# A change to a kernel

A Trainium2 kernel in raw Bass. Each change is traced through the code before it is run; then its result is given, and at the end why.

## The inputs

From the reference program:

~~~python
D_MODEL = 1024
BATCH = 1
SEQ = 1024
DEPTH = 1
DEC_BATCH = 8
DEC_SEQ = 8
PAST_LEN = 1024
PAGE_SIZE = 128
HEAD_DIM = 64
RWKV_HEADS = 4
RWKV_W = RWKV_HEADS * HEAD_DIM
W_LORA = 32
A_LORA = 32
G_LORA = 64
RWKV_PROJ = 3 * RWKV_W + W_LORA + A_LORA + G_LORA
GN_EPS = 64e-5
GMLP_GROUPS = 4
GMLP_W = GMLP_GROUPS * HEAD_DIM
CHUNK = 128
LN_EPS = 1e-5
SB_HEADS = 8
SB_W = SB_HEADS * HEAD_DIM
Q_BLOCK = 128
SB_BIAS_INIT = -6.0
D_MIX = RWKV_W + GMLP_W + SB_W
P_TOTAL = RWKV_PROJ + 2 * GMLP_W + 3 * SB_W
N_GROUPS = 4
EXPERTS_PER_GROUP = 4
N_EXPERTS = N_GROUPS * EXPERTS_PER_GROUP
TOP_K = 2
D_EXPERT = 256
N_MOD = 6
RMS_EPS = 1e-6
kernel_name = "hymba_rwkv7_gmlp_stickbreak_hmoe_step"
~~~

The reference program's inputs, by name, type and shape:

~~~text
x_prompt: float32 [1, 1024, 1024]
x_sample: float32 [8, 8, 1024]
cache_k: float32 [1, 80, 128, 8, 64]
cache_v: float32 [1, 80, 128, 8, 64]
page_table: int32 [8, 8]
state_rwkv: float32 [1, 8, 4, 64, 64]
state_rwkv_shift: float32 [1, 8, 896]
c_prompt: float32 [1, 1024]
c_sample: float32 [8, 1024]
norm1_g: float32 [1, 1024]
norm2_g: float32 [1, 1024]
w_mod: float32 [1, 1024, 6144]
b_mod: float32 [1, 6144]
w_in: float32 [1, 1024, 2944]
rwkv_mu: float32 [1, 896]
rwkv_w0: float32 [1, 256]
rwkv_w_up: float32 [1, 32, 256]
rwkv_a0: float32 [1, 256]
rwkv_a_up: float32 [1, 32, 256]
rwkv_g_up: float32 [1, 64, 256]
rwkv_k_k: float32 [1, 256]
rwkv_k_a: float32 [1, 256]
rwkv_r_k: float32 [1, 4, 64]
rwkv_ln_g: float32 [1, 256]
rwkv_ln_b: float32 [1, 256]
gmlp_ln_g: float32 [1, 256]
gmlp_ln_b: float32 [1, 256]
gmlp_ws: float32 [1, 4, 128, 128]
gmlp_bs: float32 [1, 4, 128]
sb_bias: float32 [1, 8]
w_out: float32 [1, 1024, 1024]
router_g_w: float32 [1, 1024, 4]
router_g_b: float32 [1, 4]
router_e_w: float32 [1, 1024, 16]
router_e_b: float32 [1, 16]
exp_wg: float32 [1, 16, 1024, 256]
exp_wu: float32 [1, 16, 1024, 256]
exp_wd: float32 [1, 16, 256, 1024]
final_g: float32 [1024]
~~~

## The kernel

This version passes the check below. Parts that the changes do not touch are left out, as marked.

~~~python
from contextlib import ExitStack
import numpy as np
import concourse.bass as bass
from concourse import mybir
F32 = mybir.dt.float32
I32 = mybir.dt.int32
U32 = mybir.dt.uint32
ALU = mybir.AluOpType
ACT = mybir.ActivationFunctionType
AXX = mybir.AxisListType.X
P = 128
D = 1024
KT = D // P
SEQ, SB, ST = 1024, 8, 8
NS = SB * ST
TOK = SEQ + NS
NT = SEQ // P
# ... lines 18 to 22 left out
GW, GG = 256, 4
SBW, SH = 512, 8
# ... lines 25 to 27 left out
NE, DE, NGR = 16, 256, 4
UNIT = 64
EU = -(-((2 * TOK + NE * (UNIT - 1)) // UNIT) // 2) * 2
# ... lines 31 to 60 left out
def wait_apart(eng, sem, value, passed):
    eng.wait_ge(sem, value)
    eng.sem_inc(passed, 1)
def out_banks(keep, u):
    at = (0, 5)[u]
    return keep["banks"][:, at:at + 2, :].rearrange("p b c -> p (b c)")
def out_product(nc, keep, n, half, ks):
    m, lo = rows_of(n), half * 512
    for k in ks:
        last = nc.tensor.matmul(out_banks(keep, n % 2)[0:m, lo:lo + 512], keep["mT"][:, k, n * P:n * P + m],
                                keep["w_out"][:, k, lo:lo + 512], start=(k == 0), stop=(k == KT - 1), skip_group_check=True)
    return last
class Phase:
# ... lines 74 to 83 left out
    def sb(self, name, shape, dt=F32):
        return self.ctx.enter_context(self.nc.sbuf_tensor(f"{self.name}_{name}", shape, dt))
    def ps(self, name, shape, dt=F32):
        return self.ctx.enter_context(self.nc.psum_tensor(f"{self.name}_{name}", shape, dt))
    def sem(self, name):
        self.semaphores.append(self.nc.alloc_semaphore(name=f"{self.name}_{name}"))
        return self.semaphores[-1]
def bc(ap, axis, n):
    return ap.unsqueeze(axis).to_broadcast([*ap.shape[:axis], n, *ap.shape[axis:]])
# ... lines 93 to 98 left out
        for at, half in enumerate((0, HD)):
# ... lines 100 to 116 left out
def rows_of(n):
    return NS if isinstance(n, int) and n == NT else P
# ... lines 119 to 124 left out
def front(nc, T, keep):
    hT, v_sb, v_g, R, c_T, ident = (keep[x_] for x_ in ("hT", "v_sb", "v_g", "R", "c_T", "ident"))
    MR, RING, QUADS = SB + 1, 4, P // MOD_M
    w_view = T["w_mod"].rearrange("(k p) n -> p k n", p=P)
    columns = T["w_in"].rearrange("(k p) n -> p k n", p=P)
    x_tiles = T["x_prompt"].rearrange("(n p) d -> n p d", p=P)
    wv = keep["mT"][:, :, 0:GW + SBW]
    BY_DVE = 5
    with Phase(nc, "fr") as ph:
# ... lines 134 to 141 left out
        gain_T, shift_T = ph.sb("gain_T", [P, KT, MR]), ph.sb("shift_T", [P, KT, MR])
        ss, ms, rt, rstd = (ph.sb(x_, [P, NT + 1]) for x_ in ("ss", "ms", "rt", "rstd"))
        ps_c, ps_mod = ph.ps("ps_c", [P, KT + 1, MR]), ph.ps("ps_mod", [P, MOD_COLS])
# ... lines 145 to 155 stand in the diff
            return big[:, n % 2, :].rearrange("p (k t) -> p k t", k=KT)
        with nc.Block() as block:
            @block.sync
            def _(sp):
                sp.dma_start(c_in[0:SB, :], T["c_sample"]).then_inc(s["c_loaded"], 16)
                sp.dma_start(c_in[SB:MR, :], T["c_prompt"]).then_inc(s["c_loaded"], 16)
                sp.dma_start(g_rows[:, :], T["norm1_g"].rearrange("a (k p) -> (a k) p", p=P)).then_inc(s["c_loaded"], 16)
                sp.dma_start(bias[:, :], T["b_mod"][:, 0:QUADS * MOD_COLS]).then_inc(s["bias_loaded"], 16)
                def load_x(n):
                    sp.dma_start(x_of(n), T["x_sample"] if n == NT else x_tiles[n, :, :]).then_inc(x_loaded[n], 16)
                load_x(0)
                for k in range(KT):
                    load_x(k + 1)
                    if k >= RING:
# ... lines 170 to 176 stand in the diff
                                 columns[:, x_ * KT // 2:(x_ + 1) * KT // 2, OG:OG + GW]).then_inc(keep["w_u_loaded"], 16)
                sp.wait_ge(s["vs_kept"], NT + 1)
                sp.dma_start(T["v_prompt"].rearrange("(n p) c -> p n c", p=P), v_sb[:, 0:NT, :]).then_inc(keep["v_stored"], 16)
                sp.dma_start(T["v_sample"], v_sb[0:NS, NT, :]).then_inc(keep["v_stored"], 16)
            @block.gpsimd
            def _(pool):
                build(pool)
                h_s = hT[:, :, SEQ:TOK].rearrange("p k (b t) -> p k b t", b=SB)
                pool.wait_ge(s["h_kept"], NT + 1)
                pool.wait_ge(s["mod_ready"], 2)
                for k in range(KT):
                    last = nc.gpsimd.tensor_tensor(h_s[:, k, :, :], h_s[:, k, :, :], bc(gain_T[:, k, 0:SB], 2, ST), ALU.mult)
                last.then_inc(s["s_scaled"], 1)
                pool.wait_ge(s["s_scaled"], 1)
                for k in range(KT):
                    last = nc.gpsimd.tensor_tensor(h_s[:, k, :, :], h_s[:, k, :, :], bc(shift_T[:, k, 0:SB], 2, ST), ALU.add)
                last.then_inc(s["s_ready"], 1)
            @block.scalar
            def _(act):
# ... lines 196 to 210 left out
                act.wait_ge(s["h_kept"], NT + 1)
                act.wait_ge(s["mod_ready"], 2)
                for half in range(2):
                    for k in range(BY_DVE, KT):
                        at = slice(half * 512, half * 512 + 512)
                        nc.scalar.activation(hT[:, k, at], hT[:, k, at], ACT.Identity, scale=gain_T[:, k, SB:MR],
# ... lines 217 to 223 stand in the diff
                pe.wait_ge(built, 10)
                pe.wait_ge(s["silu_done"], 1)
# ... lines 226 to 232 left out
                def turn(n):
                    m = rows_of(n)
                    pe.wait_ge(s["scaled"], n + 1)
                    if n >= 2:
                        pe.wait_ge(s["h_kept"], n - 1)
                    for k in range(KT):
                        last = nc.tensor.transpose(ps_h(n)[:, k, 0:m], x_of(n)[:, k * P:(k + 1) * P], ident[0:m, 0:m])
                    last.then_inc(s["turned"], 1)
                def modulate(k):
# ... lines 242 to 245 left out
                    last.then_inc(s["mod_step"], 1)
# ... lines 247 to 250 left out
                    modulate(k)
                pe.wait_ge(s["rows_kept"], 1)
# ... lines 253 to 274 stand in the diff
                dve.wait_ge(s["cT_zeroed"], 1)
                dve.wait_ge(s["c_turned"], 1)
                nc.vector.tensor_copy(c_T[:, :, 0:MR], ps_c[:, 0:KT, :]).then_inc(s["cT_ready"], 1)
                nc.vector.tensor_copy(g_T[:, :], ps_c[:, KT, 0:KT]).then_inc(s["cT_ready"], 1)
                def norm(n):
                    m = rows_of(n)
                    at = slice(n, n + 1)
# ... lines 282 to 287 left out
                def keep_h(n):
                    m = rows_of(n)
                    dve.wait_ge(s["turned"], n + 1)
                    nc.vector.tensor_copy(hT[:, :, n * P:n * P + m], ps_h(n)[:, :, 0:m]).then_inc(s["h_kept"], 1)
# ... lines 292 to 297 left out
                nc.vector.tensor_copy(rows[:, :], ps_mod[:, :]).then_inc(s["rows_kept"], 1)
# ... lines 299 to 319 left out
                    nc.vector.tensor_copy(v_sb[0:m, n, :], big[0:m, n % 2, 512:1024]).then_inc(s["vs_kept"], 1)
# ... lines 321 to 325 left out
def chunk_masks(nc, pool, keep, built):
    masks, own, I2, ident = (keep[x_] for x_ in ("masks", "own", "I2", "ident"))
    count = [0]
    def step(ins):
        count[0] += 1
        ins.then_inc(built, 1)
        pool.wait_ge(built, count[0])
    def select(ap, op, base, pattern, mult):
        step(nc.gpsimd.affine_select(out=ap, in_=ap, compare_op=op, fill=0.0, base=base, pattern=pattern,
                                     channel_multiplier=mult))
# ... lines 336 to 348 left out
def rwkv_project(nc, T, keep, mod_rows):
    hT, R, B, ends, gates = (keep[x_] for x_ in ("hT", "R", "B", "ends", "rwkv_g"))
    mT, c_T, head_ones, ident, last_rows = (keep[x_] for x_ in ("mT", "c_T", "head_ones", "ident", "last_rows"))
# ... lines 352 to 361 left out
    for at in ((2, 0), (2, 1), (6, 1), (6, 2)):
        mods_at.pop(at)
    for at in ((3, 2), (4, 2), (5, 2), (5, 0), (4, 1)):
# ... lines 365 to 372 left out
    with Phase(nc, "rp") as ph:
# ... lines 374 to 403 left out
        with nc.Block() as block:
            @block.sync
            def _(sp):
                def load(n):
# ... lines 408 to 461 left out
            def _(pool):
                chunk_masks(nc, pool, keep, s["masks_built"])
# ... lines 464 to 639 left out
            def _(dve):
                V = nc.vector
                count = [0]
                def step(ins):
                    count[0] += 1
                    ins.then_inc(s["did"], 1)
                    dve.wait_ge(s["did"], count[0])
# ... lines 647 to 671 left out
                def done(f, what):
# ... lines 673 to 682 left out
                    V.scalar_tensor_tensor(B[:, 0, f, :], t_x, -1.0, B[:, 0, f, :], ALU.mult, ALU.mult).then_inc(s["did"], 1)
# ... lines 684 to 697 left out
                    V.tensor_tensor(r, r, t_l[f], ALU.mult).then_inc(s["did"], 1)
                    V.tensor_copy(ends[:, f, 0:NC], t_l[f][:, C - 1:SEQ:C]).then_inc(s["did"], 1)
                    V.tensor_copy(ends[:, f, NC:], t_l[f][:, SEQ + ST - 1::ST]).then_inc(s["did"], 1)
# ... lines 701 to 735 left out
def rwkv_chunks(nc, T, keep):
    gates = keep["rwkv_g"]
    R, B, mT, ends = keep["R"], keep["B"], keep["mT"], keep["ends"]
# ... lines 739 to 742 left out
    L_, N_ = 0, 1
# ... lines 744 to 749 left out
    with Phase(nc, "rc") as ph:
        RING = 3
# ... lines 752 to 757 left out
        X, W = ph.sb("X", [P, 2, 4, C]), ph.sb("W", [P, 2, 4, C])
# ... lines 759 to 780 left out
        with nc.Block() as block:
# ... lines 782 to 804 left out
            def _(pe):
# ... lines 806 to 863 left out
                def square(n, k):
                    L, N = pw[:, (k - 1) % RING, L_, :, :], pw[:, (k - 1) % RING, N_, :, :]
# ... lines 866 to 1123 left out
                    def step(i, ins):
                        ins.then_inc(g["normed"], 1)
                        dve.wait_ge(g["normed"], STEPS_OF_NORM * n + i)
# ... lines 1127 to 1246 left out
    hT, mT, v_g, ident = keep["hT"], keep["mT"], keep["v_g"], keep["ident"]
# ... lines 1248 to 1264 left out
        def groups(t, part, size=None):
# ... lines 1266 to 1288 left out
            def _(pool):
                nc.gpsimd.memset(ws_s[:, :, :], 0.0).then_inc(zeroed, 1)
                pool.wait_ge(loaded, 16 * (3 + 2 * GG + SB))
                nc.gpsimd.affine_select(out=ws[:, :, :], in_=ws[:, :, :], compare_op=ALU.is_ge, fill=0.0, base=0,
                                        pattern=[[0, GG], [-1, P]], channel_multiplier=1).then_inc(masked, 1)
                nc.gpsimd.affine_select(out=ws_s[:, :, :], in_=ws_s[:, :, :], compare_op=ALU.is_ge, fill=0.0, base=0,
                                        pattern=[[0, GG], [-1, NS]], channel_multiplier=1).then_inc(masked, 1)
# ... lines 1296 to 1326 left out
            def _(act):
                for rows, tiles, _, _ in parts:
                    nc.scalar.activation(v_g[rows, tiles, :], v_g[rows, tiles, :], ACT.Gelu_apprx_tanh).then_inc(gelus, 1)
                for i, (rows, _, n, _) in enumerate(parts):
                    act.wait_ge(did, LN_STEPS // 2 * i + 6)
                    nc.scalar.activation(st[2][rows, i, 0:n], st[1][rows, i, 0:n], ACT.Sqrt).then_inc(rooted, 1)
                for f, ps in enumerate((ps_u, ps_u1)):
                    act.wait_ge(u_done, f + 1)
                    nc.scalar.activation(mT[:, 2 + f, :], ps[:, 0:TOK], ACT.Gelu_apprx_tanh).then_inc(u_kept, 1)
                act.wait_ge(turned, 1)
                nc.scalar.activation(wsT[:, :, :].rearrange("p g t -> p (g t)"), ps_s[:, :], ACT.Copy).then_inc(turned_kept, 1)
                nc.scalar.activation(ws_sT[:, :, :].rearrange("p g t -> p (g t)"), ps_u[0:NS, 0:GG * NS],
                                     ACT.Copy).then_inc(turned_kept, 1)
# ... lines 1340 to 1342 left out
                def step(ins):
                    count[0] += 1
                    ins.then_inc(did, 1)
                    dve.wait_ge(did, count[0])
# ... lines 1347 to 1375 left out
def attention(nc, T, keep):
    hT, mT, v_sb, v_new, qs, ks = (keep[x_] for x_ in ("hT", "mT", "v_sb", "v_new", "qs", "ks"))
    ident, neg_from = keep["ident"], keep["neg_from"]
    w_view = T["w_in"].rearrange("(k p) n -> p k n", p=P)
    WT, TT = 512, 512 // P
    THIRDS = ((0, 363), (363, 726), (726, TOK))
    steps = []
    for run in range(SEQ // WT):
        tiles = list(range(TT * run + TT - 1, -1, -1))
        lows = [max(0, s - TT * run) * P for s in tiles]
        for s, lo, before in zip(tiles, lows, [WT, *lows]):
# ... lines 1387 to 1393 left out
    with Phase(nc, "at") as ph:
# ... lines 1395 to 1420 left out
        with nc.Block() as block:
# ... lines 1422 to 1514 left out
                def values(j, i):
                    run, s, lo, _, first, final = steps[i]
                    if diagonal(2 * i):
                        pe.wait_ge(g["a_masked"], j * n_diag + diag_before[2 * i + 2])
                    pe.wait_ge(g["a_done"], j * NB + 2 * i + 2)
                    if first:
                        pe.wait_ge(g["k_tok_kept"], TOK_PARTS * (j + 1))
                        if j or run:
                            pe.wait_ge(g["run_kept"], j * NR + run)
                    for h, rows in enumerate(HALVES):
                        at = j * P + h * HD
                        nc.tensor.matmul(ps_o[rows, lo:WT], v_sb[:, s, at:at + HD], A[:, (2 * i + h) % BUF, lo:WT],
                                         start=first, stop=final, skip_group_check=True).then_inc(g["av_done"], 1)
# ... lines 1528 to 1556 left out
            def _(act):
# ... lines 1558 to 1580 left out
                for j in range(PAIRS):
                    lo = THIRDS[2][0]
                    for x_, scale in enumerate((HD ** -0.5, 1.0)):
                        for c in range(3):
                            act.wait_ge(g["proj_done"], 6 * j + 3 * x_ + c + 1)
                            hi = min(THIRDS[c][1], SEQ)
# ... lines 1587 to 1601 left out
            def _(dve):
# ... lines 1603 to 1617 left out
                def carry(j, i):
                    _, _, _, before, first, _ = steps[i]
# ... lines 1620 to 1647 left out
def sampled_attention(nc, T, keep):
    mT, v_new, qs, ks = keep["mT"], keep["v_new"], keep["qs"], keep["ks"]
# ... lines 1650 to 1656 left out
    with Phase(nc, "sa") as ph:
# ... lines 1658 to 1681 left out
        flat = lambda ap: ap.rearrange("p f b c -> p (f b c)")
        row = lambda ap: ap.rearrange("p n c -> p (n c)")
        with nc.Block() as block:
            @block.sync
            def _(sp):
                sp.dma_start(bias[:, :], T["sb_bias"].to_broadcast([P, SH])).then_inc(g["bias_loaded"], 16)
                def load_values(b, u, pages):
                    wait_apart(sp, g["values_done"], b + 1, g["passed"])
                    load_pages(sp, T["cache_v"], v[:, u, :, :], pages, v_loaded[u])
                def load(b, u):
                    wait_apart(sp, g["turned"], b * NPAGE + NPAGE, g["passed"])
                    pages = pages_of(sp, table, b)
                    load_pages(sp, T["cache_k"], k[:, u, :, :], pages, k_loaded[u])
                    load_values(b, u, pages)
                for b in range(2):
                    load_values(b, b, pages_of(sp, table, b))
                with sp.Fori(1, SB // 2) as i:
                    for u in range(2):
                        load(i * 2 + u, u)
            @block.gpsimd
            def _(pool):
                nc.gpsimd.memset(mask[:, :, :], 1.0).then_inc(g["masked"], 1)
                pool.wait_ge(g["masked"], 1)
                nc.gpsimd.affine_select(out=mask[:, :, :], in_=mask[:, :, :], compare_op=ALU.is_gt, fill=0.0, base=0,
                                        pattern=[[ST, SB], [1, ST]], channel_multiplier=-1).then_inc(g["masked"], 1)
                pool.wait_ge(g["masked"], 2)
                nc.gpsimd.affine_select(out=mask[:, :, :], in_=mask[:, :, :], compare_op=ALU.is_ge, fill=0.0, base=0,
                                        pattern=[[-ST, SB], [0, ST]], channel_multiplier=1).then_inc(g["masked"], 1)
                def stage(b, u, r):
                    wait_apart(pool, g["rows_done"], 2 * b + 2, g["stage_passed"])
                    for x_ in range(2):
                        rows = slice(x_ * HD, x_ * HD + HD)
                        nc.gpsimd.tensor_copy(q_seq[rows, u, :, x_ * ST:x_ * ST + ST], qs[rows, :, bass.ds(b * ST, ST)]).then_inc(g["q_staged"], 1)
                pool.wait_ge(g["masked"], 3)
                pool.wait_ge(g["q_ready"], 3)
                each(pool, SB, stage)
            @block.tensor
            def _(pe):
                pe.sem_inc(g["turned"], 2 * NPAGE)
# ... lines 1721 to 1771 left out
                def values(b, u, r):
                    pe.wait_ge(v_loaded[u], r * (16 * NPAGE) + 16 * NPAGE)
                    pe.wait_ge(g["rows_kept"], b + 1)
                    pe.wait_ge(g["a_done"], b + 3)
                    for n in range(NPAGE):
                        for f in range(FT):
                            last = nc.tensor.matmul(ps_y[group(f, TWO), 0:P], A[:, u, n, f * TWO:(f + 1) * TWO], v[:, u, n, f * P:(f + 1) * P],
                                                    start=(n == 0), stop=(n == NPAGE - 1))
                    last.then_inc(g["values_done"], 1)
# ... lines 1781 to 1859 left out
            def _(dve):
                count = [0]
                def step(ins, sem="did"):
                    if sem == "did":
                        count[0] += 1
                    ins.then_inc(g[sem], 1)
                    if sem == "did":
                        dve.wait_ge(g["did"], count[0])
                dve.sem_inc(g["a_in_done"], 2)
                dve.sem_inc(g["y_kept"], 2)
                dve.sem_inc(g["rows_kept"], 1)
# ... lines 1871 to 1925 left out
                    nc.vector.tensor_copy(y_rows[:, :], ps_y[:, 0:P]).then_inc(g["rows_kept"], 1)
# ... lines 1927 to 1954 left out
def out_project(nc, T, keep, mod_rows, h2_rows):
    mT, x1, logits, ident = keep["mT"], keep["x1"], keep["logits"], keep["ident"]
    NL = NGR + NE
    with Phase(nc, "op") as ph:
# ... lines 1959 to 1966 left out
        gated, squares, h2 = (ph.sb(x_, [P, 2, D]) for x_ in ("gated", "squares", "h2"))
# ... lines 1968 to 1974 left out
        stored = keep["h2_stored"]
        x_loaded = [ph.sem(f"x_loaded{x_}") for x_ in range(2)]
        with nc.Block() as block:
# ... lines 1978 to 1998 left out
            def _(pool):
                nc.gpsimd.memset(wr[:, :, :], 0.0).then_inc(s["padded"], 1)
                for what, dst in ((2, gate), (4, gain), (3, shift)):
                    load_mod_sampled(pool, dst["s"], mod_rows, what, s["mod_s_loaded"])
# ... lines 2003 to 2039 left out
                    nc.tensor.matmul(ps_l[0:m, 0:NL], by_group[:, 0:m], add_groups[:, 0:NL], start=True, stop=True).then_inc(s["routed"], 1)
# ... lines 2041 to 2095 left out
            def _(dve):
# ... lines 2097 to 2100 left out
                dve.sem_inc(s["routed"], 1)
# ... lines 2102 to 2113 left out
                def norm(n, u, r):
# ... lines 2115 to 2143 left out
                    dve.wait_ge(stored[u], r * 16 + 16)
# ... lines 2145 to 2148 left out
                def keep_logits(n, u, r):
                    m = rows_of(n)
                    dve.wait_ge(s["routed"], n + 2)
                    nc.vector.tensor_tensor(logits[0:m, bass.ds(n, 1), :].squeeze(1), ps_l[0:m, 0:NL], br[0:m, :],
                                            ALU.add).then_inc(s["logits_kept"], 1)
                ahead(dve, NT + 1, norm, keep_logits)
def experts(nc, T, keep, mod_rows, h2_rows, slot_rows):
    logits, slots, gates, neg_ones = keep["logits"], keep["slots"], keep["gates"], keep["neg_ones"]
    ident, unit_expert = keep["ident"], keep["expert"]
    N, EG = NT + 1, NE // NGR
# ... lines 2159 to 2165 stand in the diff
        return eng.value_load(unit_expert[0:1, EU:EU + 1], min_val=(2 * TOK // UNIT + 1) // 2 - 1, max_val=ROUNDS - 1)
    def unit_of(u, r, last):
        return r + last + 1 if u else r
    def rounds(eng, last, first, body):
        with eng.Fori(first, ROUNDS - 1) as r:
            with eng.If(last > r):
                body(r)
    with Phase(nc, "ex") as ph:
        low_first = ph.sb("low_first", [P, EG])
        before = ph.sb("before", [P, P])
        experts_before = ph.sb("experts_before", [P, NE, NE])
        starts, tiles_at, rows_at = ph.sb("starts", [P, MAX_TILES]), ph.sb("tiles_at", [P, EU]), ph.sb("rows_at", [P, UNIT])
        token_i, token_f = ph.sb("token_i", [P, N], I32), ph.sb("token_f", [P, N])
# ... lines 2179 to 2186 left out
        tiles, first = ph.sb("tiles", [P, NE]), ph.sb("first", [P, NE])
        cmp1, cmp2, cmp3 = ph.sb("cmp1", [P, NE, MAX_TILES]), ph.sb("cmp2", [P, NE, NE]), ph.sb("cmp3", [P, EU, NE])
        slot_f, expert_f = ph.sb("slot_f", [P, N * 2]), ph.sb("expert_f", [P, EU + 1])
        slot_i, part_i = ph.sb("slot_i", [P, N * 2], I32), ph.sb("part_i", [P, 2, N * 2], I32)
        part_f = ph.sb("part_f", [P, 2, N * 2])
        unit_token, row_hot = ph.sb("unit_token", [P, N * 2, EU]), ph.sb("row_hot", [P, N * 2, UNIT])
        used, cmp4 = ph.sb("used", [P, 1]), ph.sb("cmp4", [P, EU // 2 - 1])
        iota_i, iota_j, iota_r = ph.sb("iota_i", [P, EU], I32), ph.sb("iota_j", [P, MAX_TILES], I32), ph.sb("iota_r", [P, UNIT], I32)
        flat = lambda t, size: t[:, :, :].rearrange("p k t -> p (k t)")[:, 0:size]
        w1 = flat(keep["mT"], 4 * KT * DE).rearrange("p (u x k f) -> p u x k f", u=2, x=2, k=KT)
        wd = flat(keep["hT"], 2 * FK * D).rearrange("p (u k d) -> p u k d", u=2, k=FK)
        token, here = ph.sb("token", [P, EU], U32), ph.sb("here", [P, 1], U32)
        x, xt = ph.sb("x", [P, D]), ph.sb("xt", [P, KT, P])
        hid, hid_T = ph.sb("hid", [P, 2, DE]), ph.sb("hid_T", [P, FK, UNIT])
        y, zeros = ph.sb("y", [P, 2, D // 2]), ph.sb("zeros", [P, D])
        zeros_ready, zeros_stored = ph.sem("zeros_ready"), ph.sem("zeros_stored")
        ps_x, ps_g = ph.ps("ps_x", [P, KT, P]), ph.ps("ps_g", [P, 2, 2 * DE])
        ps_h, ps_y = ph.ps("ps_h", [P, FK, P]), ph.ps("ps_y", [P, 2, D // 2])
        ps_before, ps_total = (ps_y[:, x_, 0:NE * N * 2].rearrange("p (e n) -> p e n", e=NE) for x_ in range(2))
# ... lines 2206 to 2215 stand in the diff
                last = last_round(sp)
                def expert_of(unit):
                    return sp.value_load(unit_expert[0:1, bass.ds(unit, 1)], min_val=0, max_val=NE - 1)
                def unless_held(u, r, load, skip):
                    e = expert_of(unit_of(u, r, last))
                    if isinstance(r, int) and r == 0:
                        load(e)
                        return
                    with sp.If(e != expert_of(unit_of(u, r, last) - 1)):
                        load(e)
# ... lines 2226 to 2237 stand in the diff
                                     ).then_inc(wd_loaded[u], 16)
                    wait_apart(sp, s["down_done"], r * 2 + u + 1, s["passed"])
                    unless_held(u, r, load, lambda: sp.sem_inc(wd_loaded[u], 16))
# ... lines 2241 to 2259 left out
            def _(pool):
# ... lines 2261 to 2278 left out
                pool.wait_ge(s["tokens_kept"], 1)
                def gather(r):
                    wait_apart(pool, s["turned"], r + 1, s["x_free"])
                    for u, rows in enumerate(HALVES):
                        nc.gpsimd.tensor_copy(here[rows, :], token[rows, bass.ds(unit_of(u, r, last), 1)]).then_inc(s["here"], 1)
                    wait_apart(pool, s["here"], r * 2 + 2, s["x_free"])
                    nc.gpsimd.indirect_dma_start(x[:, :], None, h2_rows, bass.IndirectOffsetOnAxis(
                        ap=here[:, 0:1], axis=0)).then_inc(s["gathered"], 16)
                gather(0)
                nc.gpsimd.memset(zeros[:, :], 0.0).then_inc(zeros_ready, 1)
# ... lines 2289 to 2302 stand in the diff
                            final = nc.tensor.matmul(ps_tokens[rows], row_hot[0:m, at, :], unit_token[0:m, at, :], start=(at == 0),
                                                    stop=(at == 2 * N - 1), skip_group_check=True)
# ... lines 2305 to 2310 stand in the diff
                    pe.wait_ge(s["gathered"], r * 16 + 16)
                    wait_apart(pe, s["x_kept"], r + 1, s["turn_passed"])
                    for k in range(KT):
                        final = nc.tensor.transpose(ps_x[:, k, :], x[:, :].rearrange("t (p k) -> t k p", k=KT)[:, k, :], ident[:, :])
                    final.then_inc(s["turned"], 1)
                def gate_up(i, u, r):
                    pe.wait_ge(w1_loaded[u], r * 32 + 32)
                    pe.wait_ge(s["x_kept"], r + 2)
# ... lines 2319 to 2326 stand in the diff
                    pe.wait_ge(s["upped"], i + 3)
                    pe.wait_ge(s["hid_kept"], i + 1)
                    for k in range(FK):
                        final = nc.tensor.transpose(ps_h[:, k, :], hid[:, u, :].rearrange("t (p k) -> t k p", k=FK)[:, k, :], ident[:, :])
                    final.then_inc(s["hid_turned"], 1)
                def down(i, u, r):
                    pe.wait_ge(wd_loaded[u], r * 16 + 16)
                    pe.wait_ge(s["hid_kept"], i + 2)
                    pe.wait_ge(s["y_kept"], i + 1)
                    for k in range(FK):
                        for x_, rows in enumerate(HALVES):
                            final = nc.tensor.matmul(ps_y[rows, u, :], hid_T[:, k, :], wd[:, u, k, x_ * (D // 2):(x_ + 1) * (D // 2)],
                                                    start=(k == 0), stop=(k == FK - 1))
                    final.then_inc(s["down_done"], 1)
# ... lines 2341 to 2362 left out
                act.sem_inc(s["y_kept"], 2)
                act.sem_inc(s["gated"], 2)
# ... lines 2365 to 2390 left out
            def _(dve):
                count = [0]
                def step(ins):
                    count[0] += 1
                    ins.then_inc(did, 1)
                    dve.wait_ge(did, count[0])
# ... lines 2397 to 2435 left out
                step(V.tensor_copy(tiles_at[:, :], iota_i[:, :]))
                step(V.tensor_copy(rows_at[:, :], iota_r[:, :]))
                step(V.tensor_copy(token_f[:, :], token_i[:, :]))
# ... lines 2439 to 2441 left out
                                          counts[:, :, :].rearrange("p e n -> p (e n)"), 0.0, ALU.mult, ALU.add))
                step(V.tensor_tensor(cmp1[:, :, :], bc(run[:, :, 2 * N], 2, MAX_TILES), bc(starts[:, :], 1, NE), ALU.is_gt))
# ... lines 2444 to 2476 stand in the diff
                dve.sem_inc(s["x_kept"], 1)
                dve.sem_inc(s["upped"], 2)
                dve.sem_inc(s["hid_kept"], 1)
                dve.sem_inc(s["hid_turned"], 2)
                def keep_x(r):
                    dve.wait_ge(s["turned"], r + 2)
                    dve.wait_ge(s["gu_done"], r * 2 + 2)
                    nc.vector.tensor_copy(xt[:, :, :], ps_x[:, :, :]).then_inc(s["x_kept"], 1)
                def up(i, u):
                    dve.wait_ge(s["gu_done"], i + 3)
                    dve.wait_ge(s["hid_turned"], i + 1)
                    nc.vector.tensor_copy(hid[UNIT:P, u, :], ps_g[UNIT:P, u, 0:DE]).then_inc(s["upped"], 1)
                def keep_hidden(i):
                    dve.wait_ge(s["hid_turned"], i + 3)
                    dve.wait_ge(s["down_done"], i + 2)
                    nc.vector.tensor_copy(hid_T[:, :, :], ps_h[:, :, 0:UNIT]).then_inc(s["half_kept"], 1)
                    dve.wait_ge(s["half_kept"], i + 1)
                    nc.vector.tensor_tensor(hid_T[:, :, :], hid_T[:, :, :], ps_h[:, :, UNIT:P], ALU.mult).then_inc(s["hid_kept"], 1)
# ... lines 2495 to 2498 left out
                def both(r):
                    keep_x(r + 1)
                    keep_hidden(r * 2 + 1)
                    up(r * 2 + 2, 0)
                    keep_hidden(r * 2 + 2)
# ... lines 2504 to 2516 stand in the diff
        ss, ms, rt, rstd = (ph.sb(x_, [P, NT + 1]) for x_ in ("ss", "ms", "rt", "rstd"))
# ... lines 2518 to 2534 stand in the diff
                    m = rows_of(n)
                    sp.wait_ge(s["y_done"], n + 1)
                    out = T["y_sample"] if m == NS else y_tiles[n, :, :]
                    sp.dma_start(out, y[0:m, n % 2, :]).then_inc(stored[n % 2], 16)
                for u in range(2):
                    sp.wait_ge(stored[u], 16 * len(range(u, NT + 1, 2)))
            @block.tensor
            def _(pe):
                for n in range(NT + 1):
                    m = rows_of(n)
                    pe.wait_ge(gathered[n], 32)
                    pe.wait_ge(s["weighted"], 2 * n + 2)
                    if n >= 4:
                        pe.wait_ge(s["mixed"], n - 3)
                    for half in range(2):
                        at = slice(half * (D // 2), (half + 1) * (D // 2))
                        for c in range(2):
                            last = nc.tensor.matmul(ps[0:m, n % 4, at], diag[0:m, n % 4, c, 0:m], rows_at(n)[0:m, c, at],
                                                    start=(c == 0), stop=(c == 1))
                    last.then_inc(s["added"], 1)
# ... lines 2555 to 2609 left out
def build(nc, T, scratch):
    keep = {}
    mod_rows = scratch("mod_rows", [SB + 1, 6 * D])
    h2_rows, slot_rows = scratch("h2_rows", [TOK, D]), scratch("slot_rows", [EU * UNIT, D])
    with Phase(nc, "all") as whole:
        for name in ("ident", "head_ones", "neg_from", "neg_ones"):
            keep[name] = whole.sb(name, [P, P])
        keep["mT"], keep["hT"] = whole.sb("mT", [P, KT, TOK]), whole.sb("hT", [P, KT, TOK])
# ... lines 2618 to 2622 left out
        with Phase(nc, "rwkv") as rw:
# ... lines 2624 to 2627 left out
            with Phase(nc, "kv") as kv:
                keep["v_new"] = kv.sb("v_new", [NS, SBW])
                keep["qs"] = kv.sb("qs", [P, SH // 2, NS])
                keep["ks"] = kv.sb("ks", [P, SH // 2, NS])
# ... lines 2632 to 2634 left out
                with Phase(nc, "mix") as mix:
# ... lines 2636 to 2639 left out
                    keep["w_u_loaded"], keep["at_w_loaded"], keep["shift_stored"] = (mix.sem(x_) for x_ in ("w_u_loaded", "at_w_loaded", "shift_stored"))
                    front(nc, T, keep)
                    keep["rp_w"], keep["rp_w_loaded"] = mix.sb("rp_w", [P, 2, KT, P]), [mix.sem(f"rp_w_loaded{u}") for u in range(2)]
# ... lines 2643 to 2649 left out
        keep["x1"] = whole.sb("x1", [P, NT + 1, D])
        keep["logits"] = whole.sb("logits", [P, NT + 1, NGR + NE])
        keep["slots"] = whole.sb("slots", [P, 2 * (NT + 1)], U32)
        keep["gates"] = whole.sb("gates", [P, NT + 1, 2])
        keep["expert"] = whole.sb("expert", [P, EU + 1], I32)
        keep["gate2"] = {"p": whole.sb("gate2_p", [P, D]), "s": whole.sb("gate2_s", [NS, D])}
# ... lines 2656 to 2661 stand in the diff
          'c_sample', 'norm1_g', 'norm2_g', 'w_mod', 'b_mod', 'w_in', 'rwkv_mu', 'rwkv_w0', 'rwkv_w_up', 'rwkv_a0',
          'rwkv_a_up', 'rwkv_g_up', 'rwkv_k_k', 'rwkv_k_a', 'rwkv_r_k', 'rwkv_ln_g', 'rwkv_ln_b', 'gmlp_ln_g',
          'gmlp_ln_b', 'gmlp_ws', 'gmlp_bs', 'sb_bias', 'w_out', 'router_g_w', 'router_g_b', 'router_e_w',
          'router_e_b', 'exp_wg', 'exp_wu', 'exp_wd', 'final_g']
SHAPES = {'x_prompt': (SEQ, D), 'x_sample': (NS, D), 'cache_k': (80, PAGE, SBW), 'cache_v': (80, PAGE, SBW),
# ... lines 2667 to 2669 left out
          'gmlp_bs': (GG, P), 'router_g_w': (D, 4), 'router_e_w': (D, NE), 'exp_wg': (NE, D, DE),
          'exp_wu': (NE, D, DE), 'exp_wd': (NE, DE, D)}
# ... lines 2672 to 2678 left out
    arrays, T = {}, {}
# ... lines 2680 to 2683 left out
        T[name] = nc.dram_tensor(f"in_{name}", a.shape, mybir.dt.from_np(a.dtype), kind="ExternalInput").ap()
    for name, shape, _ in OUTPUTS:
        T[name] = nc.dram_tensor(f"out_{name}", shape, F32, kind="ExternalOutput").ap()
# ... lines 2687 to 2697 left out
~~~

## The check

Each version is built for the chip and then run in the instruction-level simulator with its race detector on. The run must end, and the outputs must be finite and agree with the reference within bounds. A version can fail by a data race, a semaphore race, a deadlock, NaN or inf, wrong values, a read of memory that it has not written, or a refusal by the build. The simulator fills memory that was never written with NaN and refuses most reads of bytes that still belong to an earlier tile.

## Change 1, to the kernel above

~~~diff
--- before.py
+++ after.py
@@ -145,11 +145,11 @@
         ps_T, big = ph.ps("ps_T", [P, MOD_COLS // P, QUADS, MOD_M]), ph.ps("big", [P, 2, 1024])
         build, built = constants(nc, ph, keep)
         names = ("c_loaded bias_loaded silu_done c_turned cT_zeroed cT_ready sq_done ms_done rt_done rstd_done scaled turned "
-                 "h_kept mod_step rows_kept mod_turned mod_ready h_by_dve h_by_act s_scaled s_ready v_done vg_kept vs_kept")
+                 "h_kept mod_step rows_kept mod_turned mod_ready h_by_dve h_by_act s_scaled s_ready g_done v_done vg_kept vs_kept")
         s = {x_: ph.sem(x_) for x_ in names.split()}
         x_loaded = [ph.sem(f"x_loaded{n}") for n in range(NT + 1)]
         w_loaded = [ph.sem(f"w_loaded{u}") for u in range(RING)]
-        wv_loaded = ph.sem("wv_loaded")
+        wv_loaded = [ph.sem(f"wv_loaded{x_}") for x_ in range(2)]
         def x_of(n):
             return R[0:rows_of(n), n, 0:D] if n < RF else x_own[0:rows_of(n), n - RF, :]
         def ps_h(n):
@@ -170,7 +170,7 @@
                         sp.wait_ge(s["mod_step"], k - RING + 1)
                     sp.dma_start(w[k % RING], w_view[:, k, 0:QUADS * MOD_COLS]).then_inc(w_loaded[k % RING], 16)
                 for lo, hi, at in ((0, GW, OG + GW), (GW, GW + SBW, OQ + 2 * SBW)):
-                    sp.dma_start(wv[:, :, lo:hi], columns[:, :, at:at + hi - lo]).then_inc(wv_loaded, 16)
+                    sp.dma_start(wv[:, :, lo:hi], columns[:, :, at:at + hi - lo]).then_inc(wv_loaded[lo > 0], 16)
                 sp.wait_ge(s["turned"], 2)
                 for x_ in range(2):
                     sp.dma_start(R[:, x_, 0:KT // 2 * GW].rearrange("p (k c) -> p k c", c=GW),
@@ -217,7 +217,7 @@
                                              bias=shift_T[:, k, SB:MR]).then_inc(s["h_by_act"], 1)
                 for n in range(NT + 1):
                     m = rows_of(n)
-                    act.wait_ge(s["v_done"], n + 1)
+                    act.wait_ge(s["g_done"], n + 1)
                     nc.scalar.activation(v_g[0:m, n, :], big[0:m, n % 2, 0:GW], ACT.Copy).then_inc(s["vg_kept"], 1)
             @block.tensor
             def _(pe):
@@ -253,22 +253,25 @@
                 for c in range(MOD_COLS // P):
                     last = nc.tensor.transpose(ps_T[:, c, :, :].rearrange("p j m -> p (j m)"), rows[:, c * P:(c + 1) * P], ident[:, :])
                 last.then_inc(s["mod_turned"], 1)
-                pe.wait_ge(wv_loaded, 32)
+                def values(n, col, lo, hi, kept, done):
+                    m = rows_of(n)
+                    if n >= 2:
+                        pe.wait_ge(kept, n - 1)
+                    for k in range(KT):
+                        last = nc.tensor.matmul(big[0:m, n % 2, col:col + hi - lo], hT[:, k, n * P:n * P + m], wv[:, k, lo:hi],
+                                                start=(k == 0), stop=(k == KT - 1))
+                    last.then_inc(done, 1)
+                pe.wait_ge(wv_loaded[0], 16)
                 for n in range(NT + 1):
-                    m = rows_of(n)
                     if n == NT:
                         pe.wait_ge(s["s_ready"], 1)
                     elif n % (NT // 2) == 0:
                         pe.wait_ge(s["h_by_dve"], (n // (NT // 2) + 1) * BY_DVE)
                         pe.wait_ge(s["h_by_act"], (n // (NT // 2) + 1) * (KT - BY_DVE))
-                    if n >= 2:
-                        pe.wait_ge(s["vg_kept"], n - 1)
-                        pe.wait_ge(s["vs_kept"], n - 1)
-                    for col, lo, hi in ((0, 0, GW), (512, GW, GW + SBW)):
-                        for k in range(KT):
-                            last = nc.tensor.matmul(big[0:m, n % 2, col:col + hi - lo], hT[:, k, n * P:n * P + m], wv[:, k, lo:hi],
-                                                    start=(k == 0), stop=(k == KT - 1))
-                    last.then_inc(s["v_done"], 1)
+                    values(n, 0, 0, GW, s["vg_kept"], s["g_done"])
+                pe.wait_ge(wv_loaded[1], 16)
+                for n in range(NT + 1):
+                    values(n, 512, GW, GW + SBW, s["vs_kept"], s["v_done"])
             @block.vector
             def _(dve):
                 nc.vector.memset(c_T[:, :, :], 0.0).then_inc(s["cT_zeroed"], 1)
@@ -2159,7 +2162,8 @@
     MAX_TILES = -(-TOK // UNIT)
     FK, ROUNDS = DE // P, EU // 2
     HALVES = [slice(0, UNIT), slice(UNIT, P)]
-    PICKED, PLACED, HOT, EXPERT = 34, 54, 61, 68
+    PICKED, EXPERT, PLACED, HOT = 34, 54, 60, (66, 69)
+    SHARES = ((0, 5), (5, N))
     LOG_UNIT = UNIT.bit_length() - 1
     def last_round(eng):
         eng.wait_ge(keep["routed"], 1)
@@ -2206,10 +2210,10 @@
         ps_tokens = ps_h[:, :, :].rearrange("p k c -> p (k c)")[:, 0:EU]
         built, did, exped, counted, tabled = (ph.sem(x_) for x_ in ("built", "did", "exped", "counted", "tabled"))
         keep["routed"] = ph.sem("routed")
-        names = ("turned x_kept tokens_kept here gu_done gated upped hid_turned half_kept hid_kept down_done y_kept "
+        names = ("turned x_kept tokens_kept here gu_half gu_done gated upped hid_turned half_kept hid_kept down_done y_kept "
                  "gathered passed turn_passed x_free all_stored")
         s = {x_: ph.sem(x_) for x_ in names.split()}
-        w1_loaded, wd_loaded, stored = ([ph.sem(f"{x_}{u}") for u in range(2)] for x_ in ("w1_loaded", "wd_loaded", "stored"))
+        w1_loaded, w1_rest, wd_loaded, stored = ([ph.sem(f"{x_}{u}") for u in range(2)] for x_ in ("w1_loaded", "w1_rest", "wd_loaded", "stored"))
         with nc.Block() as block:
             @block.sync
             def _(sp):
@@ -2226,12 +2230,21 @@
                     with sp.Else():
                         skip()
                 def load_w1(u, r):
+                    def load_half(e, half, loaded):
+                        ks = slice(half * (KT // 2), (half + 1) * (KT // 2))
+                        for x_, name in enumerate(("exp_wg", "exp_wu")):
+                            sp.dma_start(w1[:, u, x_, ks, :],
+                                         T[name][bass.ds(e, 1), :, :].squeeze(0).rearrange("(p k) f -> p k f", k=KT)[:, ks, :]).then_inc(loaded, 16)
                     def load(e):
-                        for x_, name in enumerate(("exp_wg", "exp_wu")):
-                            sp.dma_start(w1[:, u, x_, :, :],
-                                         T[name][bass.ds(e, 1), :, :].squeeze(0).rearrange("(p k) f -> p k f", k=KT)).then_inc(w1_loaded[u], 16)
-                    wait_apart(sp, s["gu_done"], r * 2 + u + 1, s["passed"])
-                    unless_held(u, r, load, lambda: sp.sem_inc(w1_loaded[u], 32))
+                        load_half(e, 0, w1_loaded[u])
+                        wait_apart(sp, s["gu_done"], r * 2 + u + 1, s["passed"])
+                        load_half(e, 1, w1_rest[u])
+                    def skip():
+                        sp.sem_inc(w1_loaded[u], 32)
+                        wait_apart(sp, s["gu_done"], r * 2 + u + 1, s["passed"])
+                        sp.sem_inc(w1_rest[u], 32)
+                    wait_apart(sp, s["gu_half"], r * 2 + u + 1, s["passed"])
+                    unless_held(u, r, load, skip)
                 def load_wd(u, r):
                     def load(e):
                         sp.dma_start(wd[:, u, :, :], T["exp_wd"][bass.ds(e, 1), :, :].squeeze(0).rearrange("(p k) d -> p k d", k=FK)
@@ -2289,14 +2302,23 @@
                 pool.wait_ge(zeros_ready, 1)
                 rounds(pool, last, 1, gather)
                 gather(last)
+                pool.wait_ge(s["all_stored"], 2)
+                pool.wait_ge(zeros_stored, (ROUNDS - 1) * 16)
+                for n in range(N):
+                    m = rows_of(n)
+                    for c in range(2):
+                        nc.gpsimd.indirect_dma_start(token_rows(keep, n)[0:m, c, :], None, slot_rows, bass.IndirectOffsetOnAxis(
+                            ap=slots[0:m, n * 2 + c:n * 2 + c + 1], axis=0)).then_inc(keep["gathered"][n], 16)
             @block.tensor
             def _(pe):
                 pe.wait_ge(built, 8)
                 pe.wait_ge(did, PICKED)
                 for out, w in ((ps_before, before), (ps_total, neg_ones)):
                     nc.tensor.matmul(out, w[:, :], chosen[:, :, :].rearrange("p n e -> p e n"), start=True, stop=True).then_inc(counted, 1)
-                pe.wait_ge(did, HOT)
                 for n in range(N):
+                    for part, (lo, hi) in enumerate(SHARES):
+                        if n == lo:
+                            pe.wait_ge(did, HOT[part])
                     for c in range(2):
                         m, at = rows_of(n), n * 2 + c
                         for rows in HALVES:
@@ -2305,6 +2327,7 @@
                 final.then_inc(tabled, 1)
                 last = last_round(pe)
                 pe.sem_inc(s["turned"], 1)
+                pe.sem_inc(s["gu_half"], 2)
                 pe.sem_inc(s["gu_done"], 2)
                 pe.sem_inc(s["down_done"], 2)
                 def turn(r):
@@ -2319,8 +2342,12 @@
                     pe.wait_ge(s["gated"], i + 1)
                     pe.wait_ge(s["upped"], i + 1)
                     for k in range(KT):
+                        if k == KT // 2:
+                            pe.wait_ge(w1_rest[u], r * 32 + 32)
                         for x_, rows in enumerate(HALVES):
                             final = nc.tensor.matmul(ps_g[rows, u, 0:DE], xt[:, k, HALVES[u]], w1[:, u, x_, k, :], start=(k == 0), stop=(k == KT - 1))
+                        if k == KT // 2 - 1:
+                            final.then_inc(s["gu_half"], 1)
                     final.then_inc(s["gu_done"], 1)
                 def turn_hidden(i, u):
                     pe.wait_ge(s["gated"], i + 3)
@@ -2444,33 +2471,36 @@
                 step(V.tensor_reduce(tiles[:, :], cmp1[:, :, :], axis=AXX, op=ALU.add))
                 step(V.tensor_tensor(cmp2[:, :, :], bc(tiles[:, :], 1, NE), experts_before[:, :, :], ALU.mult))
                 step(V.tensor_reduce(first[:, :], cmp2[:, :, :], axis=AXX, op=ALU.add))
+                step(V.tensor_tensor(cmp3[:, :, :], bc(tiles_at[:, :], 2, NE), bc(first[:, :], 1, EU), ALU.is_ge))
+                step(V.tensor_reduce(expert_f[:, 0:EU], cmp3[:, :, :], axis=AXX, op=ALU.add))
+                step(V.tensor_scalar(expert_f[:, 0:EU], expert_f[:, 0:EU], -1.0, None, ALU.add))
+                step(V.tensor_tensor(used[:, :], first[:, NE - 1:NE], tiles[:, NE - 1:NE], ALU.add))
+                step(V.tensor_tensor(cmp4[:, :], used[:, :].to_broadcast([P, EU // 2 - 1]),
+                                     tiles_at[:, :].rearrange("p (t u) -> p t u", u=2)[:, 1:, 0], ALU.is_gt))
+                step(V.tensor_reduce(expert_f[:, EU:EU + 1], cmp4[:, :], axis=AXX, op=ALU.add))
+                step(V.tensor_copy(unit_expert[:, :], expert_f[:, :]))
+                assert count[0] == EXPERT + 1, count[0]
+                dve.sem_inc(keep["routed"], 1)
                 by_choice = lambda ap: ap.rearrange("p e n -> p n e")
                 step(V.tensor_tensor(place[:, :, :], by_choice(run[:, :, 0:2 * N]), by_choice(ps_before), ALU.subtract))
                 step(V.scalar_tensor_tensor(place[:, :, :], bc(first[:, :], 1, 2 * N), float(UNIT), place[:, :, :], ALU.mult, ALU.add))
                 step(V.tensor_tensor(place[:, :, :], place[:, :, :], chosen[:, :, :], ALU.mult))
                 step(V.tensor_reduce(slot_f[:, :], place[:, :, :], axis=AXX, op=ALU.add))
                 step(V.tensor_copy(slot_i[:, :], slot_f[:, :]))
-                step(V.tensor_copy(slots[:, :], slot_f[:, :]))
                 assert count[0] == PLACED, count[0]
                 step(V.tensor_scalar(part_i[:, 0, :], slot_i[:, :], LOG_UNIT, None, ALU.logical_shift_right))
                 step(V.tensor_scalar(part_i[:, 1, :], slot_i[:, :], UNIT - 1, None, ALU.bitwise_and))
                 step(V.tensor_copy(part_f[:, :, :], part_i[:, :, :]))
-                step(V.tensor_tensor(row_hot[:, :, :], bc(part_f[:, 1, :], 2, UNIT), bc(rows_at[:, :], 1, 2 * N), ALU.is_equal))
-                step(V.tensor_tensor(unit_token[:, :, :], bc(part_f[:, 0, :], 2, EU), bc(tiles_at[:, :], 1, 2 * N), ALU.is_equal))
-                for c in range(2):
-                    mine = unit_token[:, :, :].rearrange("p (n c) u -> p n c u", c=2)[:, :, c, :]
-                    step(V.tensor_tensor(mine, mine, bc(token_f[:, :], 2, EU), ALU.mult))
-                assert count[0] == HOT, count[0]
-                step(V.tensor_tensor(cmp3[:, :, :], bc(tiles_at[:, :], 2, NE), bc(first[:, :], 1, EU), ALU.is_ge))
-                step(V.tensor_reduce(expert_f[:, 0:EU], cmp3[:, :, :], axis=AXX, op=ALU.add))
-                step(V.tensor_scalar(expert_f[:, 0:EU], expert_f[:, 0:EU], -1.0, None, ALU.add))
-                step(V.tensor_reduce(used[:, :], tiles[:, :], axis=AXX, op=ALU.add))
-                step(V.tensor_tensor(cmp4[:, :], used[:, :].to_broadcast([P, EU // 2 - 1]),
-                                     tiles_at[:, :].rearrange("p (t u) -> p t u", u=2)[:, 1:, 0], ALU.is_gt))
-                step(V.tensor_reduce(expert_f[:, EU:EU + 1], cmp4[:, :], axis=AXX, op=ALU.add))
-                step(V.tensor_copy(unit_expert[:, :], expert_f[:, :]))
-                assert count[0] == EXPERT, count[0]
-                dve.sem_inc(keep["routed"], 1)
+                for part, (lo, hi) in enumerate(SHARES):
+                    at, m = slice(2 * lo, 2 * hi), 2 * (hi - lo)
+                    V.tensor_tensor(row_hot[:, at, :], bc(part_f[:, 1, at], 2, UNIT), bc(rows_at[:, :], 1, m), ALU.is_equal).then_inc(did, 1)
+                    V.tensor_tensor(unit_token[:, at, :], bc(part_f[:, 0, at], 2, EU), bc(tiles_at[:, :], 1, m), ALU.is_equal).then_inc(did, 1)
+                    count[0] += 2
+                    dve.wait_ge(did, count[0])
+                    mine = unit_token[:, at, :].rearrange("p (n c) u -> p n c u", c=2)
+                    step(V.tensor_tensor(mine, mine, bc(bc(token_f[:, lo:hi], 2, 2), 3, EU), ALU.mult))
+                    assert count[0] == HOT[part], count[0]
+                step(V.tensor_copy(slots[:, :], slot_f[:, :]))
                 last = last_round(dve)
                 dve.wait_ge(tabled, 1)
                 V.tensor_copy(token[:, :], ps_tokens).then_inc(s["tokens_kept"], 1)
@@ -2504,13 +2534,14 @@
                     up(r * 2 + 3, 1)
                 rounds(dve, last, 0, both)
                 keep_hidden(last * 2 + 1)
+def token_rows(keep, n):
+    of_tile = lambda t, at: t[:, :, :].rearrange("p k t -> p (k t)")[:, at * 2 * D:(at + 1) * 2 * D].rearrange("p (c d) -> p c d", c=2)
+    return of_tile(keep["mT"], n) if n < 4 else of_tile(keep["hT"], n - 4) if n < NT else keep["final_rows"][:, :, :]
 def combine(nc, T, keep, slot_rows):
     x1, slots, gates, ident = keep["x1"], keep["slots"], keep["gates"], keep["ident"]
     gate, final = keep["gate2"], keep["final"]
     with Phase(nc, "cb") as ph:
-        flat = lambda t: t[:, :, :].rearrange("p k t -> p (k t)")[:, 0:8 * D].rearrange("p (n c d) -> p n c d", c=2, d=D)
-        early, late, final_rows = flat(keep["mT"]), flat(keep["hT"]), ph.sb("final_rows", [P, 2, D])
-        rows_at = lambda n: early[:, n] if n < 4 else late[:, n - 4] if n < NT else final_rows[:, :, :]
+        rows_at = lambda n: token_rows(keep, n)
         diag = ph.sb("diag", [P, 4, 2, P])
         mixed, squares = ph.sb("mixed", [P, 2, D]), ph.sb("squares", [P, D])
         y = ph.sb("y", [P, 2, D])
@@ -2518,17 +2549,10 @@
         ps = ph.ps("ps", [P, 4, D])
         names = "weighted added mixed summed sq_done ms_done rt_done rstd_done y_done"
         s = {x_: ph.sem(x_) for x_ in names.split()}
-        gathered = [ph.sem(f"gathered{n}") for n in range(NT + 1)]
+        gathered = keep["gathered"]
         stored = [ph.sem(f"stored{u}") for u in range(2)]
         y_tiles = T["y_prompt"].rearrange("(n p) d -> n p d", p=P)
         with nc.Block() as block:
-            @block.gpsimd
-            def _(pool):
-                for n in range(NT + 1):
-                    m = rows_of(n)
-                    for c in range(2):
-                        nc.gpsimd.indirect_dma_start(rows_at(n)[0:m, c, :], None, slot_rows, bass.IndirectOffsetOnAxis(
-                            ap=slots[0:m, n * 2 + c:n * 2 + c + 1], axis=0)).then_inc(gathered[n], 16)
             @block.sync
             def _(sp):
                 for n in range(NT + 1):
@@ -2656,6 +2680,7 @@
         keep["final"], keep["gate2_loaded"] = whole.sb("final", [P, D]), whole.sem("gate2_loaded")
         out_project(nc, T, keep, mod_rows, h2_rows)
         products.__exit__()
+        keep["final_rows"], keep["gathered"] = whole.sb("final_rows", [P, 2, D]), [whole.sem(f"gathered{n}") for n in range(NT + 1)]
         experts(nc, T, keep, mod_rows, h2_rows, slot_rows)
         combine(nc, T, keep, slot_rows)
 INPUTS = ['x_prompt', 'x_sample', 'cache_k', 'cache_v', 'page_table', 'state_rwkv', 'state_rwkv_shift', 'c_prompt',
~~~

### Trace

1. Hunks in order.
- `front`: semaphore `g_done` added; `wv_loaded` becomes a list of two; ACT waits on `g_done`; the PE product loop over `big` splits into a `GW` pass and a `GW:GW+SBW` pass.
- `experts` constants: `PICKED, EXPERT, PLACED, HOT = 34, 54, 60, (66, 69)`, `SHARES`.
- `experts` semaphores `gu_half`, `w1_rest`; `load_w1` loads in two halves of k.
- Pool: the combine gathers are added after `gather(last)`.
- PE: waits per share; initial `gu_half` of 2; a mid-loop wait and increment in `gate_up`.
- DVE: the expert table and `routed` come before `place`; `used` is recomputed; one-hot work is in shares; `slots` is last.
- `combine`: its Pool block is removed; `final_rows` and `gathered` live in `whole`.

2. `front` loads. `wv_loaded[lo > 0]` indexes with False for lo=0 and True for lo=256, so each semaphore gets one DMA of 16. PE waits `wv_loaded[0]` 16 before columns 0:256 of `wv`, and `wv_loaded[1]` 16 before 256:768. Each pass reads only what its wait covers.

3. `front` banks. `big` is [P, 2, 1024] fp32, or 8 KiB: slot u owns banks 2u and 2u+1. The first pass writes column 0 (bank 2u), which ACT reads; the second writes column 512 (bank 2u+1), which DVE reads. At n=0 and 1 no kept wait is made. Could `ps_h`, which views `big`, still be in use by DVE? ACT's modulation waits `h_kept` NT+1, and PE waits `h_by_act` before n=0, so every `keep_h` copy has ended. At n=2 the pass waits kept>=1 (copy 0 done); at n=8, kept>=7 (copy 6 done). ACT may still read bank 2u while PE starts the second pass, but that writes another bank; the Trainium skill's PSUM page makes a collision a matter of the same bank and quadrant.

4. `front` progress. PE now reaches the n=4 wait (`h_by_dve` 10, `h_by_act` 6) and `s_ready` before any `v_done`. Does anything feeding those waits need `v_done`? ACT finishes both halves before its `g_done` loop. Pool needs only `h_kept` and `mod_ready`. DVE's own order between its modulation and its `v_done` copies is left out; no printed line puts a copy before the second half. The second pass needs no hT wait, since the first pass already made all of them on the same engine.

5. Counts in `experts`. Old PLACED 54 came six steps after `first`, so `first` is step 48. The new order adds cmp3, reduce, minus one, `used`, cmp4, reduce, copy: 55, which equals `EXPERT + 1`. Five placing steps give 60=PLACED. Three part steps give 63; part 0 adds two and one, 66; part 1 gives 69. All asserts hold. EXPERT names 54 although the `unit_expert` copy is step 55: does a reader use it? `last_round` waits `routed`, incremented after `step` waited for 55. No printed wait uses EXPERT.

6. Values. `used` = `first[15] + tiles[15]`. `first` serves as an exclusive prefix, since `place` adds `first*UNIT`, so the sum is the total that the old reduction gave. Every operand was written by a waited step. In a share, `row_hot` and `unit_token` write different tensors from `part_f`, and `dve.wait_ge(did, count[0])` (65, then 68) precedes the in-place multiply. `bc(bc(token_f[:, lo:hi], 2, 2), 3, EU)` is [P, 5, 2, 50], then [P, 4, 2, 50], equal to `mine`; token n multiplies both choices as before.

7. PE shares. At n=0 PE waits 66, covering rows 0:10 of both one-hot tensors; n=0..4 reads 0..9. At n=5 it waits 69; n=5..8 reads 10..17. DVE writes 10:18 while PE reads 0:10, disjoint bytes. The wait values come from one engine's ordered steps. DVE reads `ps_before` (bank of `ps_y`) before PE is released into `ps_h`.

8. `routed` earlier. Is `unit_expert` rewritten after release? No; it is written once. SP's w1 load still waits `gu_half`>=1, which PE increments after its table matmuls.

9. `load_w1`. For (u, r) SP waits `gu_half`>=2r+u+1. Starting at 2, `gate_up` number i leaves 3+i; the previous use i=2(r-1)+u gives 2r+u+1. At r=0, u=1: 2, met at once. At r=1, u=0: 3, after gate_up 0. At r=24, u=1: 50, after i=47. The increment sits on the last k=3 matmul, and the Trainium skill's TensorE page says matmuls complete in program order, so half 0 is free. The other half waits `gu_done` at the same number. DMA totals are 32 per semaphore per round, and `skip` gives 32 and 32, with the same waits, so `passed` advances alike in both branches.

10. Could two rounds' increments meet one wait? The next w1_loaded increments follow `gu_half`, which follows PE's wait for r*32+32; `w1_rest` likewise follows `gu_done`. PE's new wait stands before the k=4 reads. Deadlock: half 0 goes out earlier than before, and SP's last wait in `load_w1` is the old one, so no new cycle forms.

11. Moved gathers. Tiles 0..3 write 8192 elements of `mT` (8704 long), exactly the w1 bytes; tiles 4..7 write 8192 of `hT`, including wd's 4096. Are w1 and wd still read or being loaded? Pool waits `all_stored` 2 and `zeros_stored` (ROUNDS-1)*16=384. The lines that raise both are left out; their names stand for ended stores. A stored last y follows the last `down`, and `down` follows every gate_up and load wait. `slot_rows` is then fully written.

12. Gather inputs. `slots` is DVE's step 70, waited, before `tokens_kept`; Pool waits `tokens_kept` 1 earlier, so the indices are ordered. `final_rows` is a separate [P, 2, D] tensor. Each `gathered[n]` gets 32 and combine's PE waits 32 before reading `token_rows`. These semaphores and buffers outlive the `ex` phase.

13. Space. `final_rows` adds 8 KiB during `experts`. The printed large items there are about 122 KiB in `whole` and about 40 KiB in the phase, far below 208 KiB; the full total cannot be formed.

14. Weighing. The riskiest new access is the gathers' overwrite of the w1 and wd bytes before the phase ends, closed by `pool.wait_ge(s["all_stored"], 2)`, as far as printed lines show. Residual doubt lies in the unseen raising of `all_stored` and `zeros_stored`, and in DVE's unseen order in `front`. No printed line gives a fault, so a pass is expected.

Verdict before the run: it passes the check (chance of passing: 77 in 100).

### Result

The version passed the check.

## Why change 1 passed

A near version failed with a semaphore race:

~~~text
SemaphoreRace: SP (I-11292) increments semaphore 143:ex_w1_rest0 from 32 to 64 and is not ordered after PE (I-11897)'s wait for it >= 32, which can be met by SP (I-11205) (incremented it to 16), SP (I-11206) (incremented it to 32) and also by this update: on hardware the wait may pass after either.
~~~

From that version to this one:

~~~diff
--- before.py
+++ after.py
@@ -2242,4 +2242,5 @@
                     def skip():
                         sp.sem_inc(w1_loaded[u], 32)
+                        wait_apart(sp, s["gu_done"], r * 2 + u + 1, s["passed"])
                         sp.sem_inc(w1_rest[u], 32)
                     wait_apart(sp, s["gu_half"], r * 2 + u + 1, s["passed"])
@@ -2303,4 +2304,5 @@
                 gather(last)
                 pool.wait_ge(s["all_stored"], 2)
+                pool.wait_ge(zeros_stored, (ROUNDS - 1) * 16)
                 for n in range(N):
                     m = rows_of(n)
~~~

The change splits the expert weight load in two, so the place most likely to break is `w1_rest`, a semaphore raised by DMAs in `load` and by `sp.sem_inc(w1_rest[u], 32)` in `skip`. PE waits `pe.wait_ge(w1_rest[u], r * 32 + 32)` halfway through `gate_up`.

In the near version `skip` had no wait on `gu_done`. SP had passed only `gu_half`, which PE raises at the k = `KT // 2 - 1` matmul, before PE's wait on `w1_rest`. So SP's skip could take `ex_w1_rest0` from 32 to 64 with PE's wait for 32 still pending. The message says exactly this: the increment "from 32 to 64 and is not ordered after PE (I-11897)'s wait for it >= 32". The checker's rule is that an increment which a `>=` wait did not count, and by which that wait could also be met, must be ordered after the wait or after the increments that the wait counted; in the near version SP's increment was ordered after neither, since SP had not waited for the two DMAs that raised the semaphore to 32.

Here `wait_apart(sp, s["gu_done"], r * 2 + u + 1, s["passed"])` stands in `skip` too. `gu_done` is raised by the k = `KT - 1` matmul, which PE issues after its `w1_rest` wait, so that wait has passed before SP increments. In `load` the same wait stood already.

The other differing line, `pool.wait_ge(zeros_stored, (ROUNDS - 1) * 16)`, is not tied to this message; its removal alone was not run.

The trace in hindsight. The forecast was right. Steps 9 and 10 decided it: step 9 noted that `skip` makes "the same waits", and step 10 that the `w1_rest` increments follow `gu_done`, which follows PE's own wait. That is the ordering whose absence the near run reports. The recounts agree: 48 + 7 = 55 = `EXPERT + 1`, then 60, 63, 66, 69; `gu_half` 3 + i; (25 - 1) * 16 = 384 with EU 50. Steps 4, 11 and 13 rested on left-out lines: DVE's order in `front`, the raising of `all_stored` and `zeros_stored`, and the space total. The pass settles those doubts for the simulator and the build; a chip was not run.

To carry over. When a load is split so that part of it is released by an earlier semaphore, check that every branch which raises the second part's semaphore, the skipping branch included, first waits for something that the consumer signals after its own wait on that semaphore, or for the increments that this wait counts.
